# A change to a kernel

A Trainium2 kernel in raw Bass. Each change is traced through the code before it is run; then its result is given, and at the end why.

## The inputs

From the reference program:

~~~python
D_MODEL = 1024
BATCH = 1
SEQ = 512
DEPTH = 1
CHUNK = 64
N_LEFT_CHUNKS = 8
BAND = (N_LEFT_CHUNKS + 1) * CHUNK
HEAD_DIM = 64
N_HEADS_A = 8
N_HEADS_B = 8
WIDTH_A = N_HEADS_A * HEAD_DIM
WIDTH_B = N_HEADS_B * HEAD_DIM
POOL_WINDOWS = (2, 4, 8, 16)
N_POOL_GROUPS = len(POOL_WINDOWS)
POOL_GROUP_DIM = D_MODEL // 8
WIDTH_C = N_POOL_GROUPS * POOL_GROUP_DIM
N_BRANCHES = 3
MAX_REL_DIST = 2 * CHUNK
REL_TABLE = MAX_REL_DIST + CHUNK
D_FF = 2816
CONV_WIDTH = 3
Q_BLOCK = 128
EPS = 1e-6
IN_SIZES = (WIDTH_A, WIDTH_A, WIDTH_A, WIDTH_B, WIDTH_B, WIDTH_B, WIDTH_C,
            N_BRANCHES * D_MODEL)
IN_COLS = sum(IN_SIZES)
IN_SPLITS = [int(v) for v in np.cumsum(IN_SIZES)[:-1]]
kernel_name = "hybrid_chunk_causal_gated_branches"
_drawn_inputs = setup_inputs
def setup_inputs(seed: int = 0) -> dict:
    key = jax.random.key(seed)
    ks = jax.random.split(key, 20)
    f32 = jnp.float32
    n = lambda k, shape, s: jax.random.normal(k, shape, f32) * s
    L = DEPTH
    return {
        "x": n(ks[0], (BATCH, SEQ, D_MODEL), 1.0),
        "norm_mix": 1.0 + n(ks[1], (L, D_MODEL), 0.05),
        "w_in": n(ks[2], (L, D_MODEL, IN_COLS), D_MODEL ** -0.5),
        "b_gate": n(ks[3], (L, N_BRANCHES * D_MODEL), 0.1),
        "q_norm_a": 1.0 + n(ks[4], (L, HEAD_DIM), 0.05),
        "k_norm_a": 1.0 + n(ks[5], (L, HEAD_DIM), 0.05),
        "rel_bias_a": n(ks[6], (L, N_HEADS_A, REL_TABLE), 0.5),
        "w_pool": n(ks[7], (L, N_POOL_GROUPS, POOL_GROUP_DIM, POOL_GROUP_DIM), POOL_GROUP_DIM ** -0.5),
        "pool_scale": 1.0 + n(ks[8], (L, WIDTH_C), 0.1),
        "w_branch_a": n(ks[9], (L, WIDTH_A, D_MODEL), WIDTH_A ** -0.5),
        "w_branch_b": n(ks[10], (L, WIDTH_B, D_MODEL), WIDTH_B ** -0.5),
        "w_branch_c": n(ks[11], (L, WIDTH_C, D_MODEL), WIDTH_C ** -0.5),
        "w_out": n(ks[12], (L, D_MODEL, D_MODEL), D_MODEL ** -0.5),
        "norm_ffn": 1.0 + n(ks[13], (L, D_MODEL), 0.05),
        "w_up": n(ks[14], (L, D_MODEL, 2 * D_FF), D_MODEL ** -0.5),
        "conv_w": n(ks[15], (L, CONV_WIDTH, 2 * D_FF), CONV_WIDTH ** -0.5),
        "conv_b": n(ks[16], (L, 2 * D_FF), 0.02),
        "w_down": n(ks[17], (L, D_FF, D_MODEL), D_FF ** -0.5),
    }
def setup_inputs(seed=0):
    import zlib
    import numpy as np
    out = dict(_drawn_inputs(seed))
    spreads = {}
    factors = {'q_norm_a': 8.0, 'k_norm_a': 8.0, 'conv_b': 4.229}
    for name, (base, spread) in spreads.items():
        noise = np.random.default_rng([zlib.crc32(name.encode()), seed]).standard_normal(out[name].shape)
        drawn = base * np.exp(spread * noise) if base else spread * noise
        out[name] = __import__('jax').numpy.asarray(drawn.astype(out[name].dtype))
    for name, factor in factors.items():
        out[name] = (out[name] * factor).astype(out[name].dtype)
    return out
~~~

## The kernel

This version passes the check below. Parts that the changes do not touch are left out, as marked.

~~~python
import concourse.bass as bass
from concourse import mybir
from contextlib import ExitStack
FP32 = mybir.dt.float32
F32R = mybir.dt.float32r
ACT = mybir.ActivationFunctionType
ALU = mybir.AluOpType
P = 128
S = 512
TT = S // P
D = 1024
KD = D // P
HD = 64
PAIRS = 4
WB = 512
KB = WB // P
FF = 2816
KF = FF // P
# ... lines 19 to 21 left out
MASKED = -1e30
WINDOWS = (2, 4, 8, 16)
GROUPS = (3, 2, 1, 0)
UNIT = KD * P
# ... lines 26 to 28 left out
N_QK0 = 5
N_VB = 6
# ... lines 31 to 40 stand in the diff
PROJ = (0, 1)
HEAD = (5, 2)
# ... lines 43 to 50 left out
def build(nc, x, norm_mix, w_in, b_gate, q_norm_a, k_norm_a, rel_bias_a, w_pool, pool_scale,
          w_branch_a, w_branch_b, w_branch_c, w_out, norm_ffn, w_up, conv_w, conv_b, w_down, out):
    ctx = ExitStack()
    with ctx:
        def sb(name, shape, dt=FP32):
            return ctx.enter_context(nc.sbuf_tensor(name, shape, dt))
        def sem(name):
            return ctx.enter_context(nc.semaphore(name))
        def region(kb, *specs):
            with ExitStack() as scope:
                if kb:
                    scope.enter_context(nc.sbuf_tensor(f"below_{specs[0][0]}", [P, 256 * kb], FP32))
                return [scope.enter_context(nc.sbuf_tensor(n, s, d)) for n, s, d in specs]
        w_raw = sb("w_raw", [P, 2, UNIT])
        w_hi = sb("w_hi", [P, 2, UNIT], F32R)
        w_lo = sb("w_lo", [P, 2, UNIT], F32R)
        h_hi = sb("h_hi", [P, KD, S], F32R)
        h_lo = sb("h_lo", [P, KD, S], F32R)
        ident = sb("ident", [P, P])
# ... lines 70 to 84 left out
        CW0, CW1, BG, GM, GF = (0, 0), (0, 44), (0, 88), (0, 112), (0, 120)
        CW2, CB, PSC, GQ, GK = (1, 0), (1, 44), (1, 88), (1, 92), (1, 93)
        def pcol(where, i):
            t, c = where
            return par[:, t, c + i:c + i + 1] if isinstance(i, int) else par[:, t, bass.ds(i + c, 1)]
# ... lines 90 to 95 left out
        o_hi, o_lo, gates = region(0, ("o_hi", [P, 2 * KB, S], F32R), ("o_lo", [P, 2 * KB, S], F32R),
# ... lines 97 to 110 left out
        u_pad, = region(64, ("u_pad", [P, 4, 16 + S], FP32))
        win, = region(73, ("win", [P, 2, 16 + S], FP32))
        pl_hi, = region(80, ("pl_hi", [P, 2, S], F32R))
# ... lines 114 to 122 stand in the diff
        conv_in, conv_out, sg, r_ffn = region(
            92, ("conv_in", [P, 4, 2 + S], FP32), ("conv_out", [P, 4, S], FP32),
            ("sg", [P, 2, S], FP32), ("r_ffn", [P, S], FP32))
        raw_t, t_sum = region(16, ("raw_t", [P, 2, 2, WB], FP32), ("t_sum", [P, 4, WB], FP32))
        c1, c5, c6, u3 = region(16, ("c1", [P, 2, WB], FP32), ("c5", [P, 2, WB], FP32), ("c6", [P, 2, WB], FP32),
                                ("u3", [P, 2, WB], FP32))
        w_raw2, = region(76, ("w_raw2", [P, 2, UNIT], FP32))
        s13, = region(116, ("s13", [P, 2, S], FP32))
        sq_x1, r_hi, r_lo = region(132, ("sq_x1", [P, D], FP32), ("r_hi", [P, TT, P], F32R), ("r_lo", [P, TT, P], F32R))
# ... lines 132 to 137 stand in the diff
        gmix_landed, gmix_in_psum, gmix_ready = sem("gmix_landed"), sem("gmix_in_psum"), sem("gmix_ready")
# ... lines 139 to 145 stand in the diff
        par_in_psum, par_ready = sem("par_in_psum"), sem("par_ready")
        ssq_done, ln_done, exp0_done, tok_step, rstd_ready = (sem("ssq_done"), sem("ln_done"), sem("exp0_done"),
# ... lines 148 to 171 left out
        u_init, u_stored, win_step, pl_step, pl_ready = (sem("u_init"), sem("u_stored"), sem("win_step"),
                                                         sem("pl_step"), sem("pl_ready"))
        inv_step = sem("inv_step")
        win_ready = sem("win_ready")
        pl_hi_ready, pl_lo_ready, wp_hi_ready, wp_lo_ready = (sem("pl_hi_ready"), sem("pl_lo_ready"),
# ... lines 177 to 183 stand in the diff
            sem("x1_ssq"), sem("x1_ln"), sem("x1_exp"), sem("ffn_step"), sem("diag_ready"), sem("r_in_psum"),
# ... lines 185 to 188 left out
        raw_landed, t_step, t_ready, t_stored = sem("raw_landed"), sem("t_step"), sem("t_ready"), sem("t_stored")
        d_landed = [sem(f"d_landed{i}") for i in range(4)]
# ... lines 191 to 201 left out
        def r32(ap):
            return ap.bitcast(FP32)
        def own(h):
            return slice(HD * h, HD * h + HD)
        def segs():
# ... lines 207 to 212 stand in the diff
        win_v0 = win_c[:, 0:2, V_A * P:V_A * P + WB]
        wa_v, wb_v, wc_v = (w[0].rearrange("(k p) (j c) -> p k j c", p=P, c=P)
                            for w in (w_branch_a, w_branch_b, w_branch_c))
        wo_v = w_out[0].rearrange("(k p) (h c) -> p k h c", p=P, h=2)
# ... lines 217 to 222 stand in the diff
        d_wlo = [w_lo[:, :, :], h_lo[:, 0:4, :].rearrange("p (u k) c -> p u (k c)", u=2)]
        out_v = out[0].rearrange("(t p) (h d) -> p t h d", p=P, h=2)
        @block.sync
        def _(sp):
            def x_load(t, g):
                c = slice(g * WB, g * WB + WB)
                sp.dma_start(x_in[:, t, c], xw[:, t, c]).then_inc(x_landed[t][g], 16)
            def load(n, slot, halves):
                if not (isinstance(n, int) and n < 2):
                    sp.wait_ge(lo_ready, n - 1)
                for i, src in enumerate(halves):
                    k, c = src.shape[1], src.shape[-1]
                    dst = w_raw[:, slot, i * k * c:(i + 1) * k * c].rearrange("p (k c) -> p k c", k=k)
                    sp.dma_start(dst, src).then_inc(w_landed[slot], 16)
# ... lines 237 to 264 left out
            def slot(s, qj, kj):
# ... lines 266 to 279 left out
            sp.wait_ge(negmax_ready, 8 * TT)
            sp.dma_start(wp_raw[:, :, :], w_pool[0].rearrange("g c e -> c g e")).then_inc(wp_landed, 16)
            for i in range(2):
                cols(b + 4 + i, i, win_v, GATE + 14 + i)
            with sp.Fori(0, KD // 2) as mm:
                for i in range(2):
                    m = mm * 2 + i
                    n = mm * 6 + (N_MERGE + 3 * i)
# ... lines 288 to 321 stand in the diff
                pair_load(p + 1)
            up_units(NP - 1)
            sums_store(NP - 1)
            def down_load(m, e, u, first, halves):
                if first and e == 0:
                    sp.wait_ge(lo_ready, N_DOWN - 1 + u)
                elif not first:
                    sp.wait_ge(d_lo, m - 3)
                for i, (dst, src) in enumerate(halves):
                    sp.dma_start(dst, src).then_inc(d_landed[2 * e + u], 16)
# ... lines 332 to 338 stand in the diff
                                                      (unit_half(e, 1, 1), sums_v[:, bass.ds(step, 1), 1, :])])
            def load_y(p, e):
                m = p * 2 + 2 * NP
# ... lines 342 to 363 left out
        def _(pool):
# ... lines 365 to 397 left out
            for i, g in enumerate(GROUPS):
                w = WINDOWS[g]
                pool.wait_ge(u_stored, i + 1)
                src, width, n = u_pad[:, g, :], 1, 0
                if i >= 1:
                    pool.wait_ge(pl_ready, i)
                while width < w:
                    lo = 2 * width - 1
                    dst = win[:, n % 2, :]
                    ins = pool.tensor_tensor(dst[:, lo:16 + S], src[:, lo:16 + S],
                                             src[:, lo - width:16 + S - width], ALU.add)
                    src, width, n = dst, 2 * width, n + 1
                    if width < w:
                        step += 1
# ... lines 412 to 417 stand in the diff
            act = nc.scalar.activation
            def hi(n, slot):
                a.wait_ge(w_landed[slot], ((n // 2 + 1) * 32) if isinstance(n, int) else 0)
                if not (isinstance(n, int) and n < 2):
                    a.wait_ge(unit_done, n - 1)
                act(w_hi[:, slot, :], w_raw[:, slot, :], ACT.Copy).then_inc(hi_ready, 1)
            def hi_at(n, slot, half):
                a.wait_ge(w_landed[slot], half * 32 + 32)
                a.wait_ge(unit_done, n - 1)
                act(w_hi[:, slot, :], w_raw[:, slot, :], ACT.Copy).then_inc(hi_ready, 1)
# ... lines 428 to 669 left out
            hi(b + 7, 1)
# ... lines 671 to 706 stand in the diff
            a.wait_ge(x1_ln, 1)
            act(tok[:, 3, :], tok[:, 2, :], ACT.Exp, scale=-0.5).then_inc(x1_exp, 1)
# ... lines 709 to 711 left out
            act(r_ffn[:, :], ps[:, 4, :], ACT.Copy).then_inc(r_ready, 1)
            def up(jj, first, last=False, step=None):
                for i in range(2):
                    j = jj * 2 + i
                    n = jj * 4 + (N_UP + 2 * i)
                    for gv in range(2):
                        e = 2 * i + gv
                        if last and i == 1:
                            down_hi(gv, 0, gv, 0)
                            if gv == 1:
                                down_hi(2, 1, 0, 0)
                        elif not (first and e in (0, 2)):
                            hi_at(n + gv + 2, gv, jj * 2 + (N_UP // 2 + i + 1))
                        a.wait_ge(cin_ready, jj * 4 + (e + 1))
                        if not first:
                            a.wait_ge(act_ready, jj * 2 + (i - 1))
                        act(conv_out[:, e, :], conv_in[:, e, 2:2 + S], ACT.Identity, scale=pcol(CW2, j + KF * gv),
                            bias=pcol(CB, j + KF * gv)).then_inc(tap_init, 1)
                        if step is not None and e == 1:
                            a_hi_x(step, step)
                    if last and i == 1:
                        down_hi(3, 1, 1, 0)
                    if first and i == 0:
                        hi(N_UP + 4, 0)
# ... lines 736 to 742 stand in the diff
                    a.wait_ge(d_done, m - 3)
                act(d_whi[e][:, u, 0:wide], d_raw[e][:, u, 0:wide], ACT.Copy).then_inc(d_hi, 1)
            def a_hi_x(step, e):
# ... lines 746 to 748 left out
                act(a_hi[:, e, 0:S], act_sb[:, step * 2, :], ACT.Copy).then_inc(a_hi_ready, 1)
                act(a_hi[:, e, S:UNIT], s13[:, e, :], ACT.Copy).then_inc(a_hi_ready, 1)
# ... lines 751 to 767 left out
            up(NP - 1, False, last=True, step=1)
            with a.Fori(0, 4) as kk:
                prepare_x(kk * 2 + 2, 0, kk + 1)
# ... lines 771 to 777 stand in the diff
            act(c5[:, :, :], ps[:, 6:8, :], ACT.Copy).then_inc(c_ready, 1)
            down_hi(2 * NP + 2, 0, 0, 6)
            a.wait_ge(p_done, 2)
            act(c6[:, :, :], ps[:, 0:2, :], ACT.Copy).then_inc(c_ready, 1)
# ... lines 782 to 790 left out
        def _(d):
            v = nc.vector
            def lo(n, slot):
                d.wait_ge(hi_ready, n + 1)
                v.tensor_tensor(w_lo[:, slot, :], w_raw[:, slot, :], r32(w_hi[:, slot, :]), ALU.subtract)\
                    .then_inc(lo_ready, 1)
# ... lines 797 to 1102 left out
            oc_split_lo(0)
            oc_split_lo(1)
# ... lines 1105 to 1171 stand in the diff
            v.tensor_scalar(ms, tok[:, 0, :], -0.5 / D, -0.5 * EPS, ALU.mult, ALU.add).then_inc(ffn_step, 1)
            d.wait_ge(x1_exp, 1)
            d.wait_ge(ffn_step, 1)
            v.tensor_tensor(c, r, r, ALU.mult).then_inc(ffn_step, 1)
            d.wait_ge(ffn_step, 2)
            v.tensor_tensor(c, c, ms, ALU.mult).then_inc(ffn_step, 1)
            d.wait_ge(ffn_step, 3)
            v.scalar_tensor_tensor(out=r1, in0=c, scalar=1.5, in1=r, op0=ALU.add, op1=ALU.mult).then_inc(ffn_step, 1)
# ... lines 1180 to 1209 left out
            def up(jj, last=False, step=None):
                for i in range(2):
                    n = jj * 4 + (N_UP + 2 * i)
                    for gv in range(2):
                        conv_input(jj, i, gv)
                        if last and i == 1:
                            down_lo(gv, 0, gv)
                            if gv == 1:
                                down_lo(2, 1, 0)
                        else:
                            lo(n + gv + 2, gv)
                        taps(jj, i, gv)
                        if gv == 1:
                            gated(jj, i)
# ... lines 1224 to 1232 stand in the diff
                conv_input(0, 0, 0)
                lo(N_UP + 3, 1)
# ... lines 1235 to 1249 left out
            def s_x(step, e):
# ... lines 1251 to 1253 left out
                a11, a21, a22 = act_sb[:, step * 2, 0:HT], act_sb[:, step * 2, HT:S], act_sb[:, step * 2 + 1, HT:S]
# ... lines 1255 to 1265 left out
            def s4(p):
                a21, a12 = act_sb[:, p * 2, HT:S], act_sb[:, p * 2 + 1, 0:HT]
# ... lines 1268 to 1278 left out
            def prepare_y(p, e):
                m = p * 2 + 2 * NP
                s4(p)
                down_lo(m, e, 0)
# ... lines 1283 to 1289 stand in the diff
            down_lo(3, 1, 1)
            with d.Fori(0, 4) as kk:
                prepare_x(kk * 2 + 2, 0)
                prepare_x(kk * 2 + 3, 1)
# ... lines 1294 to 1301 stand in the diff
            d.wait_ge(d_done, 2 * NP)
            d.wait_ge(u_step, 1)
            v.tensor_tensor(u3[:, :, :], ps[:, 2:4, :], c6[:, :, :], ALU.add).then_inc(u_step, 1)
            prepare_y(4, 1)
            d.wait_ge(u_step, 2)
            v.tensor_tensor(rows_of(2, 1), rows_of(2, 1), u3[:, :, :], ALU.add).then_inc(u_step, 1)
# ... lines 1308 to 1327 left out
            for q in range(2):
                o = slice(q * HT, q * HT + HT)
                v.tensor_tensor(out_sb[:, 6, o], ps[:, 1, o], x1[:, 3, o], ALU.add).then_inc(out_ready, 1)
        @block.tensor
        def _(pe):
            mm3 = nc.tensor.matmul
            def product(dst, l_hi, l_lo, r_hi, r_lo, start, stop, **kw):
# ... lines 1335 to 1350 stand in the diff
                    mm3(ps[:, V_A_BANKS[0], :], ones_heads[:, :], h_lo[:, 0, :], start=True, stop=True)
# ... lines 1352 to 1355 left out
            nc.tensor.transpose(ps[:, 0, 0:KD], g_row[:, :], ident[0:KD, 0:KD]).then_inc(gmix_in_psum, 1)
# ... lines 1357 to 1365 left out
            def value_product(bank, k, t, c, slot):
                tk = slice(t * P, t * P + P)
# ... lines 1368 to 1536 left out
            def merge(mm, i, first):
# ... lines 1538 to 1558 left out
                pe.wait_ge(lo_ready, n + 3)
# ... lines 1560 to 1563 left out
                last.then_inc(unit_done, 1)
            merge(0, 0, True)
            merge(0, 1, True)
# ... lines 1567 to 1603 stand in the diff
                pe.wait_ge(diag_ready, 1)
                mm3(ps[:, 4, :], ones_all[:, :], r_lo[:, :, :], start=True, stop=False)
                mm3(ps[:, 4, :], ones_all[:, :], r_hi[:, :, :], start=False, stop=True).then_inc(r_in_psum, 1)
            def up(jj, first):
                for i in range(2):
                    for gv in range(2):
                        e = 2 * i + gv
# ... lines 1611 to 1617 stand in the diff
            def quarter(bank, e, a_at, u, h, start, stop, banks=False):
                c = slice(h * WB, h * WB + WB)
                for i in range(2):
                    tk = slice(a_at * HT + i * P, a_at * HT + i * P + P)
# ... lines 1622 to 1671 left out
def kernel(**inputs):
# ... lines 1673 to 1678 left out
    for name in _INS:
        a = _np.ascontiguousarray(inputs[name])
        arrays[f"in_{name}_dram"] = a
        args.append(nc.dram_tensor(f"in_{name}_dram", a.shape, _mybir.dt.from_np(a.dtype), kind="ExternalInput").ap())
    args.append(nc.dram_tensor("out_0_dram", (1, S, D), _mybir.dt.float32, kind="ExternalOutput").ap())
# ... lines 1684 to 1686 left out
~~~

## The check

Each version is built for the chip and then run in the instruction-level simulator with its race detector on. The run must end, and the outputs must be finite and agree with the reference within bounds. A version can fail by a data race, a semaphore race, a deadlock, NaN or inf, wrong values, a read of memory that it has not written, or a refusal by the build. The simulator fills memory that was never written with NaN and refuses most reads of bytes that still belong to an earlier tile. The race detector takes semaphore waits and drains, with what follows from them, as order. Queue order serves between TensorE's matmuls and transposes, except in the row-tile case below; on another engine it does not order a compute instruction's write after an earlier compute instruction's read, whatever the distance. It also counts as data races, when nothing orders them, two engines on one PSUM bank and 32-partition quadrant, reads included; two matmuls from different row tiles of one tiling mode into one bank and quadrant; and two Pool instructions in which different Q7 cores both read or both write the same 16 partitions, the cores being counted from each operand's start partition. A wait on an engine's compute instruction covers its earlier compute instructions. Most reads of SBUF or PSUM bytes last written under another tensor's name are refused, padding included.

## Change 1, to the kernel above

~~~diff
--- before.py
+++ after.py
@@ -31,10 +31,14 @@
 N_SLOT = 10
 N_MERGE = N_SLOT + 4 * 8 + 2
 N_OUT = N_MERGE + 3 * KD
-N_UP = N_OUT + KD
+N_UP = N_OUT
 N_DOWN = N_UP + 2 * KF
 NP = KF // 2
 HT = S // 2
+NO = KD // 2
+MX = 7 * HT
+H2_ORDER = (4, 5, 6, 7, 0, 1, 2, 3)
+H2_BANK = (2, 3, 6, 7, 0, 1, 4, 5)
 S_OFF = (896, 1024, 512, 0)
 T_OFF = (0, 512, 1024, 896)
 SCORES = 1280
@@ -114,9 +118,14 @@
         wp_hi, wp_lo, wp_raw = region(89, ("wp_hi", [P, 4, P], F32R), ("wp_lo", [P, 4, P], F32R),
                                       ("wp_raw", [P, 4, P], FP32))
         pl_lo, pl = region(96, ("pl_lo", [P, 2, S], F32R), ("pl", [P, S], FP32))
-        x_re, m_hi, m_lo, oc_hi, oc_lo = region(
-            64, ("x_re", [P, TT, D], FP32), ("m_hi", [P, KD, S], F32R), ("m_lo", [P, KD, S], F32R),
-            ("oc_hi", [P, KB, S], F32R), ("oc_lo", [P, KB, S], F32R))
+        wraw_o, wsum_o = region(64, ("wraw_o", [P, 2, 2, WB], FP32), ("wsum_o", [P, 4, WB], FP32))
+        mx_hi01, mx_lo01 = region(80, ("mx_hi01", [P, 2, MX], F32R), ("mx_lo01", [P, 2, MX], F32R))
+        mx_hi23, mx_lo23 = region(32, ("mx_hi23", [P, 2, 8 * HT], F32R), ("mx_lo23", [P, 2, 8 * HT], F32R))
+        w_raw2o, = region(108, ("w_raw2o", [P, 2, UNIT], FP32))
+        oc_hi, oc_lo = region(112, ("oc_hi", [P, KB, S], F32R), ("oc_lo", [P, KB, S], F32R))
+        mp, mst = region(128, ("mp", [P, 2, S], FP32), ("mst", [P, 4 * HT], FP32))
+        o1, o5, o7, o_u2 = region(128, ("o1", [P, 2, WB], FP32), ("o5", [P, 2, WB], FP32), ("o7", [P, 2, WB], FP32),
+                                  ("o_u2", [P, 2, WB], FP32))
         mg, = region(136, ("mg", [P, 4, S], FP32))
         x1, = region(0, ("x1", [P, TT, D], FP32))
         act_sb, = region(32, ("act", [P, KF, S], FP32))
@@ -132,6 +141,7 @@
         a_hi, a_lo = region(124, ("a_hi", [P, 2, UNIT], F32R), ("a_lo", [P, 2, UNIT], F32R))
         out_sb, = region(92, ("out_sb", [P, 8, S], FP32))
         ps = ctx.enter_context(nc.psum_tensor("ps", [P, 8, S], FP32))
+        out_sums_dram = nc.dram_tensor("out_sums", (NO, P, 4 * WB), FP32, kind="Internal").ap()
         sums_dram = nc.dram_tensor("down_sums", (NP, P, 4 * WB), FP32, kind="Internal").ap()
         frow_dram = nc.dram_tensor("rel_bias_rows", (8, REL_ROW), FP32, kind="Internal").ap()
         x_landed = [[sem(f"x_landed{t}_{g}") for g in range(2)] for t in range(TT)]
@@ -139,7 +149,12 @@
         rows_landed, rel_landed, bias_landed, frow_stored = (sem("rows_landed"), sem("rel_landed"),
                                                              sem("bias_landed"), sem("frow_stored"))
         wp_landed = sem("wp_landed")
-        xre_landed = sem("xre_landed")
+        x1_landed = sem("x1_landed")
+        ow_hi, ow_lo, ow_done = sem("ow_hi"), sem("ow_lo"), sem("ow_done")
+        mst_step, mst_ready, mx_hi_ready, mx_lo_ready = (sem("mst_step"), sem("mst_ready"), sem("mx_hi_ready"),
+                                                         sem("mx_lo_ready"))
+        op_kept, x1_step = sem("op_kept"), sem("x1_step")
+        set_landed, set_stored = sem("set_landed"), sem("set_stored")
         w_landed = [sem("w_landed0"), sem("w_landed1")]
         hi_ready, lo_ready, unit_done = sem("hi_ready"), sem("lo_ready"), sem("unit_done")
         const_step, const_ready, rows_zero = sem("const_step"), sem("const_ready"), sem("rows_zero")
@@ -177,7 +192,6 @@
                                                               sem("wp_hi_ready"), sem("wp_lo_ready"))
         mix_done, oc_hi_ready, oc_lo_ready = sem("mix_done"), sem("oc_hi_ready"), sem("oc_lo_ready")
         sig_ab, sig_c, mg_step, mg_ready = sem("sig_ab"), sem("sig_c"), sem("mg_step"), sem("mg_ready")
-        m_hi_ready, m_lo_ready = sem("m_hi_ready"), sem("m_lo_ready")
         x1_acc, x1_ready, x1_t_done, h2_hi, h2_lo = (sem("x1_acc"), sem("x1_ready"), sem("x1_t_done"), sem("h2_hi"),
                                                      sem("h2_lo"))
         x1_ssq, x1_ln, x1_exp, ffn_step, diag_ready, r_in_psum, r_ready = (
@@ -207,6 +221,10 @@
             return [(qt, S_OFF[qt], P * (qt + 1)) for qt in (3, 2, 1, 0)]
         def seg2(qt):
             return S_OFF[qt] + (0, 1, 2, 3)[(3, 2, 0, 1).index(qt)]
+        def factors(buf01, buf23, p):
+            return buf01[:, p, :] if p < 2 else buf23[:, p - 2, 0:MX]
+        def rows_of(t, h):
+            return x1[:, t:t + 2, h * S:h * S + S]
         xw = x[0].rearrange("(t p) d -> p t d", p=P)
         win_v = w_in[0].rearrange("(k p) (j c) -> p k j c", p=P, c=P)
         win_c = w_in[0].rearrange("(k p) c -> p k c", p=P)
@@ -217,6 +235,8 @@
         wu_v = w_up[0].rearrange("(k p) (j c) -> p k j c", p=P, c=P)
         wd_v = w_down[0].rearrange("(q k p) (h c) -> p q k h c", k=2, p=P, h=2)
         sums_v = sums_dram.rearrange("q p (j c) -> p q j c", c=WB)
+        out_sums_v = out_sums_dram.rearrange("q p (j c) -> p q j c", c=WB)
+        o_raw = [w_raw[:, :, :], w_raw2o[:, :, :]]
         act_pairs = act_sb[:, :, :].rearrange("p (q k) c -> p q (k c)", k=2)
         d_raw = [w_raw[:, :, :], w_raw2[:, :, :]]
         d_whi = [w_hi[:, :, :], h_hi[:, 0:4, :].rearrange("p (u k) c -> p u (k c)", u=2)]
@@ -288,34 +308,61 @@
                     load(n, i, [wa_v[:, :, m, :], wb_v[:, :, m, :]])
                     cols(n + 1, 1 - i, win_v, m + (GATE + 2 * KD))
                     load(n + 2, i, [wc_v[:, 0:2, m, :], wc_v[:, 2:4, m, :]])
-            sp.wait_ge(pl_ready, 4)
-            sp.dma_start(x_re[:, :, :], xw).then_inc(xre_landed, 16)
             def pair_load(p):
                 sp.dma_start(raw_t[:, :, :, :].rearrange("p (o k) h c -> p o k (h c)", o=1),
                              wd_v[:, bass.ds(p, 1), :, :, :].rearrange("p o k h c -> p o k (h c)")).then_inc(raw_landed, 16)
             def sums_store(p):
-                sp.wait_ge(t_ready, p + 1)
+                sp.wait_ge(t_ready, p + (NO + 1))
                 sp.dma_start(sums_v[:, bass.ds(p, 1), :, :],
                              t_sum[:, :, :].rearrange("p (o j) c -> p o j c", o=1)).then_inc(t_stored, 16)
-            def out_units(k0):
-                for k in (k0, k0 + 1):
-                    load(N_OUT + k, k % 2, [wo_v[:, k:k + 1, h, :] for h in range(2)])
-            out_units(0)
-            out_units(2)
-            sp.wait_ge(unit_done, N_OUT)
-            pair_load(0)
-            out_units(4)
-            sums_store(0)
-            pair_load(1)
-            out_units(6)
-            sums_store(1)
+            def out_load(m, halves):
+                s, u = m // 2, m % 2
+                if m < 2:
+                    sp.wait_ge(lo_ready, N_OUT - 1 + u)
+                elif m == 3:
+                    sp.wait_ge(unit_done, N_OUT)
+                elif m > 3:
+                    sp.wait_ge(ow_lo, m - 3)
+                for dst, src in halves:
+                    sp.dma_start(dst, src).then_inc(d_landed[2 * (s % 2) + u], 16)
+            def out_half(m, i):
+                return o_raw[m // 2 % 2][:, m % 2:m % 2 + 1, i * WB:i * WB + WB]
+            def out_x(p, u):
+                m = 2 * p + u
+                sp.wait_ge(t_stored, 16 * p + 16)
+                if u == 0:
+                    out_load(m, [(out_half(m, 0), wo_v[:, 2 * p:2 * p + 1, 0, :]),
+                                 (out_half(m, 1), out_sums_v[:, p:p + 1, 0, :])])
+                else:
+                    out_load(m, [(out_half(m, 0), out_sums_v[:, p:p + 1, 2, :]),
+                                 (out_half(m, 1), out_sums_v[:, p:p + 1, 1, :])])
+            def out_y(p):
+                m = 2 * NO + 2 * p
+                out_load(m, [(out_half(m, h), wo_v[:, 2 * p + 1:2 * p + 2, h, :]) for h in range(2)])
+                out_load(m + 1, [(o_raw[p % 2][64 * r:64 * r + 64, 1:2, 0:WB],
+                                  out_sums_v[64 * r:64 * r + 64, p:p + 1, 3, :]) for r in range(2)])
+            out_x(1, 0)
+            out_x(0, 0)
+            out_x(0, 1)
+            out_x(1, 1)
+            for p in (2, 3):
+                for u in range(2):
+                    out_x(p, u)
+            sp.dma_start(x1[:, :, :], xw).then_inc(x1_landed, 16)
+            out_y(0)
             pair_load(2)
-            def up_units(p):
+            for p in range(1, NO):
+                out_y(p)
+            def up_units(p, first=False):
                 for i in range(2):
+                    if first and i == 0:
+                        sp.wait_ge(ow_lo, 4 * NO - 3)
                     cols(p * 4 + (N_UP + 2 * i), 0, wu_v, p * 2 + i)
+                    if first and i == 0:
+                        sp.wait_ge(ow_lo, 4 * NO - 2)
                     cols(p * 4 + (N_UP + 2 * i + 1), 1, wu_v, p * 2 + (KF + i))
-            with sp.Fori(0, 2) as p:
-                up_units(p)
+            up_units(0, first=True)
+            up_units(1)
             with sp.Fori(2, NP - 1) as p:
                 up_units(p)
                 sums_store(p)
@@ -332,7 +379,10 @@
             def unit_half(e, u, i):
                 return d_raw[e][:, u:u + 1, i * WB:i * WB + WB]
             def load_x(step, e, first=False):
-                sp.wait_ge(t_stored, step * 16 + 16)
+                if first:
+                    sp.wait_ge(set_stored, 16 * (NO + 1 + step))
+                else:
+                    sp.wait_ge(t_stored, step * 16 - 16)
                 down_load(step * 2, e, 0, first, [(unit_half(e, 0, 0), wd_v[:, bass.ds(step, 1), 0, 0, :]),
                                                   (unit_half(e, 0, 1), sums_v[:, bass.ds(step, 1), 0, :])])
                 down_load(step * 2 + 1, e, 1, first, [(unit_half(e, 1, 0), sums_v[:, bass.ds(step, 1), 2, :]),
@@ -412,6 +462,15 @@
                         ins.then_inc(win_step, 1)
                         pool.wait_ge(win_step, step)
                 ins.then_inc(win_ready, 1)
+            pool.wait_ge(pl_ready, 4)
+            for q in range(NO + 2):
+                if q < NO:
+                    rows_q, sums_q = wo_v[:, 2 * q:2 * q + 2, :, :], out_sums_v[:, q:q + 1, :, :]
+                else:
+                    rows_q, sums_q = wd_v[:, q - NO, :, :, :], sums_v[:, q - NO:q - NO + 1, :, :]
+                pool.dma_start(wraw_o[:, :, :, :], rows_q).then_inc(set_landed, 16)
+                pool.wait_ge(t_ready, q + 1)
+                pool.dma_start(sums_q, wsum_o[:, :, :].rearrange("p (o j) c -> p o j c", o=1)).then_inc(set_stored, 16)
         @block.scalar
         def _(act_e):
             a = act_e
@@ -671,36 +730,78 @@
             oc_split_hi(2)
             oc_split_hi(3)
             a.wait_ge(gate_stored, 2 * KD)
-            with a.Fori(0, KD // 2) as mm:
-                for i in range(2):
-                    m = mm * 2 + i
-                    n = mm * 6 + (N_MERGE + 3 * i)
-                    h3 = mm * 3
-                    for br in range(2):
-                        g = gates[:, m + KD * br, :]
-                        last = act(g, g, ACT.Sigmoid)
-                    last.then_inc(sig_ab, 1)
-                    hi_at(n + 2, i, h3 + ((N_MERGE + 3 * i + 2) // 2))
-                    hi_at(n + 3, 1 - i, h3 + ((N_MERGE + 3 * i + 3) // 2))
-                    a.wait_ge(unit_done, n + 2)
-                    act(mg[:, 3, :], ps[:, 4 * i + 2, :], ACT.Sigmoid, bias=pcol(BG, m + 2 * KD)).then_inc(sig_c, 1)
-                    hi_at(n + 4, i, h3 + ((N_MERGE + 3 * i + 4) // 2))
-                    a.wait_ge(mg_ready, m + 1)
-                    act(m_hi[:, m, :], mg[:, 0, :], ACT.Copy).then_inc(m_hi_ready, 1)
+            def out_hi(m):
+                s, u = m // 2, m % 2
+                wide = WB if m >= 2 * NO and u == 1 else UNIT
+                a.wait_ge(d_landed[2 * (s % 2) + u], (m // 4 + 1) * 32)
+                if m < 4:
+                    a.wait_ge(unit_done, N_OUT if m == 1 else N_OUT - 1)
+                else:
+                    a.wait_ge(ow_done, m - 3)
+                act(d_whi[s % 2][:, u, 0:wide], o_raw[s % 2][:, u, 0:wide], ACT.Copy).then_inc(ow_hi, 1)
+            def factors_hi(p):
+                a.wait_ge(mst_ready, p + 1)
+                dst = factors(mx_hi01, mx_hi23, p)
+                act(dst[:, 0:HT], mp[:, 0, 0:HT], ACT.Copy)
+                act(dst[:, HT:5 * HT], mst[:, :], ACT.Copy)
+                act(dst[:, 5 * HT:MX], mp[:, 1, :], ACT.Copy).then_inc(mx_hi_ready, 1)
+            for m in range(KD):
+                i, n, last_m = m % 2, N_MERGE + 3 * m, m == KD - 1
+                for br in range(2):
+                    g = gates[:, m + KD * br, :]
+                    last = act(g, g, ACT.Sigmoid)
+                last.then_inc(sig_ab, 1)
+                hi(n + 2, i)
+                if last_m:
+                    out_hi(0)
+                else:
+                    hi(n + 3, 1 - i)
+                a.wait_ge(unit_done, n + 2)
+                if m:
+                    a.wait_ge(mg_ready, m)
+                act(mg[:, 3, :], ps[:, 4 * i + 2, :], ACT.Sigmoid, bias=pcol(BG, m + 2 * KD)).then_inc(sig_c, 1)
+                if last_m:
+                    out_hi(1)
+                else:
+                    hi(n + 4, i)
+                if m >= 2 and i == 0:
+                    factors_hi(m // 2 - 1)
             a.preload_act_table_set("natural_log_exp_and_others")
             def x1_square(t):
-                a.wait_ge(x1_ready, t + 1 if t < TT - 1 else TT + 1)
+                a.wait_ge(x1_ready, 3 if t < 2 else t + 2)
                 act(sq_x1[:, :], x1[:, t, :], ACT.Square, accum_out=tok[:, 0, t:t + 1]).then_inc(x1_ssq, 1)
                 a.wait_ge(x1_ssq, t + 1)
-            for u in range(2, KD):
-                hi(N_OUT + u, u % 2)
+            def kept(dst, bank):
+                act(dst[:, :, :], ps[:, bank:bank + 2, :], ACT.Copy).then_inc(op_kept, 1)
+            def h2_split_hi(j):
+                k = H2_ORDER[j]
+                a.wait_ge(x1_t_done, j + 1)
+                act(h_hi[:, k, :], ps[:, H2_BANK[k], :], ACT.Copy, scale=pcol(GF, k)).then_inc(h2_hi, 1)
+            for m in (2, 3, 4):
+                out_hi(m)
+            factors_hi(NO - 1)
+            for m in range(5, 10):
+                out_hi(m)
+            a.wait_ge(x1_acc, 1)
+            a.wait_ge(mx_lo_ready, NO)
+            kept(o1, 0)
+            a.wait_ge(ow_done, 2 * NO - 1)
+            kept(o5, 2)
+            out_hi(10)
+            a.wait_ge(ow_done, 2 * NO)
+            kept(o7, 6)
+            for m in range(11, 4 * NO):
+                out_hi(m)
+            a.wait_ge(ow_done, 4 * NO - 3)
             hi(N_UP, 0)
+            a.wait_ge(ow_done, 4 * NO - 2)
+            hi(N_UP + 1, 1)
             x1_square(0)
+            for j in range(4):
+                h2_split_hi(j)
             x1_square(1)
-            hi(N_UP + 1, 1)
-            for k in range(KD):
-                a.wait_ge(x1_t_done, k + 1)
-                act(h_hi[:, k, :], ps[:, k, :], ACT.Copy, scale=pcol(GF, k)).then_inc(h2_hi, 1)
+            for j in range(4, KD):
+                h2_split_hi(j)
             x1_square(2)
             x1_square(3)
             act(tok[:, 2, :], tok[:, 0, :], ACT.Ln, scale=1.0 / D, bias=eps[:, :]).then_inc(x1_ln, 1)
@@ -736,7 +837,7 @@
                     a.wait_ge(conv_done, jj * 4 + (2 * i + 1))
                     act(sg[:, i, :], conv_out[:, 2 * i, :], ACT.Silu).then_inc(sg_ready, 1)
             def down_hi(m, e, u, use, wide=UNIT):
-                a.wait_ge(d_landed[2 * e + u], use * 32 + 32)
+                a.wait_ge(d_landed[2 * e + u], use * 32 + (32 * NO + 32))
                 if isinstance(m, int) and m < 4:
                     a.wait_ge(unit_done, N_DOWN - 1 if m == 0 else N_DOWN)
                 else:
@@ -771,7 +872,7 @@
                 prepare_x(kk * 2 + 3, 1, kk + 1)
             prepare_x(10, 0, 5)
             prepare_y(0, 1, 5)
-            a.wait_ge(t_stored, NP * 16)
+            a.wait_ge(t_stored, (NP - 2) * 16)
             a.wait_ge(p_done, 1)
             act(c1[:, :, :], ps[:, 4:6, :], ACT.Copy).then_inc(c_ready, 1)
             a.wait_ge(d_done, 2 * NP - 1)
@@ -1105,67 +1206,116 @@
             lo(b + 7, 1)
             oc_split_lo(2)
             oc_split_lo(3)
-            def merge(mm, i, first):
-                m = mm * 2 + i
-                n = mm * 6 + (N_MERGE + 3 * i)
-                bank = 4 * i
-                gm = [gates[:, m + KD * br, :] for br in range(2)]
+            def sums_first(raw, sums):
+                v.tensor_tensor(sums[:, 0:2, :], raw[:, :, 1, :], raw[:, 0, :, :], ALU.subtract).then_inc(t_step, 1)
+            def sums_second(q, raw, sums):
+                d.wait_ge(t_step, q * 2 + 1)
+                v.tensor_tensor(sums[:, 2, :], raw[:, 1, 1, :], sums[:, 0, :], ALU.subtract).then_inc(t_step, 1)
+                d.wait_ge(t_step, q * 2 + 2)
+                v.tensor_tensor(sums[:, 3, :], raw[:, 1, 0, :], sums[:, 2, :], ALU.subtract).then_inc(t_ready, 1)
+            def set_of_sums(q):
+                d.wait_ge(set_landed, q * 16 + 16)
+                if q:
+                    d.wait_ge(set_stored, q * 16)
+                sums_first(wraw_o, wsum_o)
+                sums_second(q, wraw_o, wsum_o)
+            def out_lo(m):
+                s, u = m // 2, m % 2
+                wide = WB if m >= 2 * NO and u == 1 else UNIT
+                d.wait_ge(ow_hi, m + 1)
+                v.tensor_tensor(d_wlo[s % 2][:, u, 0:wide], o_raw[s % 2][:, u, 0:wide], r32(d_whi[s % 2][:, u, 0:wide]),
+                                ALU.subtract).then_inc(ow_lo, 1)
+            def factor_sums(p):
+                a11, a21, a12, a22 = mp[:, 0, 0:HT], mp[:, 0, HT:S], mp[:, 1, 0:HT], mp[:, 1, HT:S]
+                s2, s1, s3, s4 = (mst[:, q * HT:q * HT + HT] for q in range(4))
+                d.wait_ge(mg_ready, 2 * p + 2)
+                v.tensor_tensor(s1, a21, a22, ALU.add)
+                v.tensor_tensor(s3, a11, a21, ALU.subtract).then_inc(mst_step, 1)
+                d.wait_ge(mst_step, 2 * p + 1)
+                v.tensor_tensor(s2, s1, a11, ALU.subtract).then_inc(mst_step, 1)
+                d.wait_ge(mst_step, 2 * p + 2)
+                v.tensor_tensor(s4, a12, s2, ALU.subtract).then_inc(mst_ready, 1)
+            def factors_lo(p):
+                d.wait_ge(mx_hi_ready, p + 1)
+                dst, h = factors(mx_lo01, mx_lo23, p), factors(mx_hi01, mx_hi23, p)
+                v.tensor_tensor(dst[:, 0:HT], mp[:, 0, 0:HT], r32(h[:, 0:HT]), ALU.subtract)
+                v.tensor_tensor(dst[:, HT:5 * HT], mst[:, :], r32(h[:, HT:5 * HT]), ALU.subtract)
+                v.tensor_tensor(dst[:, 5 * HT:MX], mp[:, 1, :], r32(h[:, 5 * HT:MX]), ALU.subtract).then_inc(mx_lo_ready, 1)
+            for m in range(KD):
+                i, n, bank, last_m = m % 2, N_MERGE + 3 * m, 4 * (m % 2), m == KD - 1
                 lo(n + 2, i)
-                if not first:
-                    d.wait_ge(m_lo_ready, m)
                 d.wait_ge(sig_ab, m + 1)
                 d.wait_ge(unit_done, n + 1)
-                v.tensor_tensor(mg[:, 0, :], ps[:, bank, :], gm[0], ALU.mult)
-                v.tensor_tensor(mg[:, 1, :], ps[:, bank + 1, :], gm[1], ALU.mult).then_inc(mg_step, 1)
+                if m:
+                    d.wait_ge(mg_ready, m)
+                v.tensor_tensor(mg[:, 0, :], ps[:, bank, :], gates[:, m, :], ALU.mult)
+                v.tensor_tensor(mg[:, 1, :], ps[:, bank + 1, :], gates[:, m + KD, :], ALU.mult).then_inc(mg_step, 1)
                 d.wait_ge(mg_step, m * 3 + 1)
                 v.tensor_tensor(mg[:, 0, :], mg[:, 0, :], mg[:, 1, :], ALU.add).then_inc(mg_step, 1)
-                lo(n + 3, 1 - i)
+                if last_m:
+                    out_lo(0)
+                else:
+                    lo(n + 3, 1 - i)
+                if m >= 2 and i == 0:
+                    factors_lo(m // 2 - 1)
                 d.wait_ge(sig_c, m + 1)
                 d.wait_ge(unit_done, n + 3)
                 v.tensor_tensor(mg[:, 2, :], ps[:, bank + 3, :], mg[:, 3, :], ALU.mult).then_inc(mg_step, 1)
                 d.wait_ge(mg_step, m * 3 + 3)
-                v.tensor_tensor(mg[:, 0, :], mg[:, 0, :], mg[:, 2, :], ALU.add).then_inc(mg_ready, 1)
-                lo(n + 4, i)
-                d.wait_ge(m_hi_ready, m + 1)
-                at = m
-                v.tensor_tensor(m_lo[:, at, :], mg[:, 0, :], r32(m_hi[:, at, :]), ALU.subtract).then_inc(m_lo_ready, 1)
-            merge(0, 0, True)
-            merge(0, 1, False)
-            with d.Fori(1, KD // 2) as mm:
-                merge(mm, 0, False)
-                merge(mm, 1, False)
-            def sums_first(p):
-                d.wait_ge(raw_landed, p * 16 + 16)
-                if not (isinstance(p, int) and p == 0):
-                    d.wait_ge(t_stored, p * 16)
-                v.tensor_tensor(t_sum[:, 0:2, :], raw_t[:, :, 1, :], raw_t[:, 0, :, :], ALU.subtract).then_inc(t_step, 1)
-            def sums_second(p):
-                d.wait_ge(t_step, p * 2 + 1)
-                v.tensor_tensor(t_sum[:, 2, :], raw_t[:, 1, 1, :], t_sum[:, 0, :], ALU.subtract).then_inc(t_step, 1)
-                d.wait_ge(t_step, p * 2 + 2)
-                v.tensor_tensor(t_sum[:, 3, :], raw_t[:, 1, 0, :], t_sum[:, 2, :], ALU.subtract).then_inc(t_ready, 1)
-            for u in range(2, KD):
-                lo(N_OUT + u, u % 2)
-                if u in (3, 5):
-                    sums_first((u - 3) // 2)
-                    sums_second((u - 3) // 2)
+                if m >= 2:
+                    d.wait_ge(mx_lo_ready, m // 2)
+                v.tensor_tensor(mp[:, i, :], mg[:, 0, :], mg[:, 2, :], ALU.add).then_inc(mg_ready, 1)
+                if last_m:
+                    out_lo(1)
+                else:
+                    lo(n + 4, i)
+                if i == 1 and not last_m:
+                    factor_sums(m // 2)
+                if 1 <= m <= NO + 2:
+                    set_of_sums(m - 1)
+            out_lo(2)
+            out_lo(3)
+            factor_sums(NO - 1)
+            out_lo(4)
+            factors_lo(NO - 1)
+            for m in range(5, 10):
+                out_lo(m)
+            d.wait_ge(op_kept, 1)
+            d.wait_ge(x1_acc, 2)
+            v.tensor_tensor(o_u2[:, :, :], ps[:, 4:6, :], o1[:, :, :], ALU.add).then_inc(x1_step, 1)
+            out_lo(10)
+            d.wait_ge(x1_landed, 16)
+            d.wait_ge(x1_step, 1)
+            v.tensor_tensor(rows_of(2, 1), rows_of(2, 1), o_u2[:, :, :], ALU.add).then_inc(x1_step, 1)
+            out_lo(11)
+            d.wait_ge(op_kept, 2)
+            d.wait_ge(x1_step, 2)
+            v.tensor_tensor(rows_of(2, 1), rows_of(2, 1), o5[:, :, :], ALU.add).then_inc(x1_step, 1)
+            out_lo(12)
+            d.wait_ge(op_kept, 3)
+            d.wait_ge(x1_step, 3)
+            v.tensor_tensor(rows_of(2, 1), rows_of(2, 1), o7[:, :, :], ALU.add).then_inc(x1_ready, 1)
+            out_lo(13)
+            v.tensor_tensor(rows_of(0, 1), rows_of(0, 1), o_u2[:, :, :], ALU.add).then_inc(x1_step, 1)
+            out_lo(14)
+            v.tensor_tensor(rows_of(2, 0), rows_of(2, 0), o_u2[:, :, :], ALU.add).then_inc(x1_step, 1)
+            out_lo(15)
             lo(N_UP, 0)
-            d.wait_ge(xre_landed, 16)
-            for t in range(TT - 1):
-                d.wait_ge(x1_acc, t + 1)
-                v.tensor_tensor(x1[:, t, :].rearrange("p (h c) -> p h c", h=2), ps[:, 2 * t:2 * t + 2, :],
-                                x_re[:, t, :].rearrange("p (h c) -> p h c", h=2), ALU.add).then_inc(x1_ready, 1)
-            for h in range(2):
-                c = slice(h * S, h * S + S)
-                if h == 0:
-                    d.wait_ge(x1_acc, TT)
-                else:
-                    d.wait_ge(unit_done, N_OUT + KD)
-                v.tensor_tensor(x1[:, TT - 1, c], ps[:, 6 + h, :], x_re[:, TT - 1, c], ALU.add).then_inc(x1_ready, 1)
             lo(N_UP + 1, 1)
-            for k in range(KD):
-                d.wait_ge(h2_hi, k + 1)
-                v.scalar_tensor_tensor(out=h_lo[:, k, :], in0=ps[:, k, :], scalar=pcol(GF, k), in1=r32(h_hi[:, k, :]),
+            d.wait_ge(x1_acc, 3)
+            v.tensor_tensor(rows_of(0, 0), rows_of(0, 0), ps[:, 0:2, :], ALU.add).then_inc(x1_ready, 1)
+            d.wait_ge(ow_done, 4 * NO - 1)
+            d.wait_ge(x1_step, 5)
+            v.tensor_tensor(rows_of(0, 1), rows_of(0, 1), ps[:, 2:4, :], ALU.add).then_inc(x1_ready, 1)
+            for t in (2, 3):
+                if t == 2:
+                    d.wait_ge(x1_acc, 4)
+                else:
+                    d.wait_ge(ow_done, 4 * NO)
+                v.tensor_tensor(x1[:, t, 0:S], x1[:, t, 0:S], ps[:, t + 4, :], ALU.add).then_inc(x1_ready, 1)
+            for j, k in enumerate(H2_ORDER):
+                d.wait_ge(h2_hi, j + 1)
+                v.scalar_tensor_tensor(out=h_lo[:, k, :], in0=ps[:, H2_BANK[k], :], scalar=pcol(GF, k), in1=r32(h_hi[:, k, :]),
                                        op0=ALU.mult, op1=ALU.subtract).then_inc(h2_lo, 1)
             ms, r, c, r1 = (tok[:, i, :] for i in (1, 3, 4, 5))
             d.wait_ge(x1_ssq, TT)
@@ -1224,9 +1374,12 @@
                         if step is not None and (i, gv) == (0, 0):
                             s_x(step, step)
                         if not last and (i, gv) == (0, 1):
-                            sums_first(jj + 1)
+                            d.wait_ge(raw_landed, jj * 16)
+                            if not (isinstance(jj, int) and jj == 1):
+                                d.wait_ge(t_stored, jj * 16 - 16)
+                            sums_first(raw_t, t_sum)
                         if not last and (i, gv) == (1, 0):
-                            sums_second(jj + 1)
+                            sums_second(jj + (NO + 1), raw_t, t_sum)
                         if step is not None and (i, gv) == ((0, 1) if last else (1, 1)):
                             a_lo_x(step, step)
             def up_first():
@@ -1283,7 +1436,8 @@
                 a_lo_y(p, e)
                 down_lo(m + 1, e, 1, WB)
             up_first()
-            with d.Fori(1, NP - 2) as jj:
+            up(1)
+            with d.Fori(2, NP - 2) as jj:
                 up(jj)
             up(NP - 2, step=0)
             up(NP - 1, last=True, step=1)
@@ -1294,8 +1448,6 @@
             prepare_x(10, 0)
             for p in range(3):
                 prepare_y(p, (p + 1) % 2)
-            def rows_of(t, h):
-                return x1[:, t:t + 2, h * S:h * S + S]
             d.wait_ge(c_ready, 3)
             v.tensor_tensor(c6[:, :, :], c6[:, :, :], c1[:, :, :], ALU.add).then_inc(u_step, 1)
             prepare_y(3, 0)
@@ -1335,16 +1487,16 @@
                 mm3(dst, l_hi, r_lo, start=start, stop=False, **kw)
                 mm3(dst, l_hi, r_hi, start=False, stop=False, **kw)
                 return mm3(dst, l_lo, r_hi, start=False, stop=stop, **kw)
-            def tile_of(n, slot, bank, channels_ready=None, midway=None, midway_at=KD // 2):
+            def tile_of(n, slot, bank, channels_ready=None, midway=None, midway_at=KD // 2, order=range(KD)):
                 pe.wait_ge(lo_ready, n + 1)
-                for k in range(KD):
+                for j, k in enumerate(order):
                     c = slice(k * P, k * P + P)
                     if channels_ready is not None:
-                        pe.wait_ge(channels_ready, k + 1)
-                    if midway is not None and k == midway_at:
+                        pe.wait_ge(channels_ready, j + 1)
+                    if midway is not None and j == midway_at:
                         midway()
                     last = product(ps[:, bank, :], w_hi[:, slot, c], w_lo[:, slot, c], h_hi[:, k, :], h_lo[:, k, :],
-                                   k == 0, k == KD - 1)
+                                   j == 0, j == KD - 1)
                 last.then_inc(unit_done, 1)
             def warm(i):
                 for _ in range(WARM[i]):
@@ -1567,37 +1719,64 @@
             with pe.Fori(1, KD // 2) as mm:
                 merge(mm, 0, False)
                 merge(mm, 1, False)
-            def out_unit(k, slot, first=False, last=False):
-                pe.wait_ge(lo_ready, k + (N_OUT + 1))
-                pe.wait_ge(m_lo_ready, k + 1)
-                for b8 in range(8):
-                    t, h = b8 // 2, b8 % 2
-                    if first and b8 == 4:
-                        pe.wait_ge(mg_ready, KD)
-                    tk, c = slice(t * P, t * P + P), slice(h * S, h * S + S)
-                    done = product(ps[:, b8, :], m_hi[:, k, tk], m_lo[:, k, tk], w_hi[:, slot, c], w_lo[:, slot, c],
-                                   first, last)
-                    if last and (h == 1 or t == TT - 1) and b8 < 7:
-                        done.then_inc(x1_acc, 1)
-                done.then_inc(unit_done, 1)
+            def out_quarter(p, bank, at, e, u, h, start, stop, **kw):
+                f_hi, f_lo, c = factors(mx_hi01, mx_hi23, p), factors(mx_lo01, mx_lo23, p), slice(h * WB, h * WB + WB)
+                each = []
+                for i in range(2):
+                    tk = slice(at * HT + i * P, at * HT + i * P + P)
+                    each.append(product(ps[:, bank + i, :], f_hi[:, tk], f_lo[:, tk], d_whi[e][:, u, c], d_wlo[e][:, u, c],
+                                        start, stop, **kw))
+                return each
             pe.wait_ge(mg_ready, KD - 1)
-            for k in range(KD):
-                out_unit(k, k % 2, first=k == 0, last=k == KD - 1)
+            for p in range(NO):
+                start, stop, e = p == 0, p == NO - 1, p % 2
+                pe.wait_ge(mx_lo_ready, p + 1)
+                pe.wait_ge(ow_lo, 2 * p + 1)
+                first = out_quarter(p, 0, 0, e, 0, 0, start, stop)
+                if stop:
+                    first[1].then_inc(x1_acc, 1)
+                out_quarter(p, 2, 2, e, 0, 1, start, stop)[1].then_inc(ow_done, 1)
+                pe.wait_ge(ow_lo, 2 * p + 2)
+                if start:
+                    pe.wait_ge(mg_ready, KD)
+                sixth = out_quarter(p, 4, 1, e, 1, 0, start, stop)
+                if stop:
+                    sixth[1].then_inc(x1_acc, 1)
+                out_quarter(p, 6, 3, e, 1, 1, start, stop)[1].then_inc(ow_done, 1)
+            for p in range(NO):
+                start, stop, e, m = p == 0, p == NO - 1, p % 2, 2 * NO + 2 * p
+                pe.wait_ge(ow_lo, m + 1)
+                if start:
+                    pe.wait_ge(op_kept, 1)
+                second = out_quarter(p, 0, 5, e, 0, 0, False, stop, skip_group_check=True)
+                if stop:
+                    second[1].then_inc(x1_acc, 1)
+                if start:
+                    pe.wait_ge(op_kept, 2)
+                out_quarter(p, 2, 4, e, 0, 1, False, stop, skip_group_check=True)[1].then_inc(ow_done, 1)
+                pe.wait_ge(ow_lo, m + 2)
+                if start:
+                    pe.wait_ge(op_kept, 3)
+                fourth = out_quarter(p, 6, 6, e, 1, 0, False, stop, skip_group_check=True)
+                if stop:
+                    fourth[0].then_inc(x1_acc, 1)
+                fourth[1].then_inc(ow_done, 1)
             def x1_transposes(t, k0, k1):
                 for k in range(k0, k1):
-                    last = nc.tensor.transpose(ps[:, k, t * P:t * P + P], x1[:, t, k * P:k * P + P], ident[:, :])
+                    last = nc.tensor.transpose(ps[:, H2_BANK[k], t * P:t * P + P], x1[:, t, k * P:k * P + P], ident[:, :])
                 return last
             pe.wait_ge(x1_ready, 2)
-            x1_transposes(0, 0, 4)
-            x1_transposes(1, 0, 4)
+            x1_transposes(2, 4, KD)
+            x1_transposes(3, 4, KD)
             pe.wait_ge(x1_ready, 3)
-            x1_transposes(2, 0, 4)
-            pe.wait_ge(x1_ready, 4)
+            for k in range(4, KD):
+                x1_transposes(0, k, k + 1)
+                x1_transposes(1, k, k + 1).then_inc(x1_t_done, 1)
+            for t in range(2):
+                x1_transposes(t, 0, 2)
+            pe.wait_ge(x1_ready, 5)
             for k in range(4):
-                x1_transposes(3, k, k + 1).then_inc(x1_t_done, 1)
-            pe.wait_ge(x1_ready, 5)
-            for k in range(4, KD):
-                for t in range(TT):
+                for t in (2, 3) if k < 2 else range(TT):
                     last = x1_transposes(t, k, k + 1)
                 last.then_inc(x1_t_done, 1)
             def spread_r():
@@ -1611,7 +1790,8 @@
                         if not first:
                             pe.wait_ge(cin_ready, jj * 4 + (e - 3))
                         tile_of(jj * 4 + (N_UP + e), gv, e, channels_ready=h2_lo if first and e == 0 else None,
-                                midway=spread_r if first and e == 1 else None, midway_at=KD - 2)
+                                midway=spread_r if first and e == 1 else None, midway_at=KD - 1,
+                                order=H2_ORDER if first and e == 0 else range(KD))
             up(0, True)
             with pe.Fori(1, KF // 2) as jj:
                 up(jj, False)
~~~

### Trace

1. The diff in order.
- Constants: `N_UP = N_OUT` (no `load` units for the out projection), plus `NO = 4`, `MX = 1792`, `H2_ORDER`, `H2_BANK`.
- Regions: `x_re`, `m_hi`, `m_lo` go. New are `wraw_o`/`wsum_o` at 64, `mx_*01` at 80, `mx_*23` at 32, `w_raw2o` at 108, `mp`/`mst` and `o1`..`o_u2` at 128; `oc_*` stays at 112.
- DRAM `out_sums`. New semaphores include `ow_*`, `mst_*`, `mx_*`, `set_landed`, `set_stored`, `x1_landed`.
- SP: `out_load`, `out_x`, `out_y`; `sums_store` threshold `p + (NO + 1)`; pair loads start at 2; `load_x` waits changed.
- Pool: six DMA load/store pairs for the sums.
- ACT: merge unrolled, with `out_hi`, `factors_hi`, `kept`, `h2_split_hi`; `down_hi` and final `t_stored` thresholds shifted.
- DVE: merge unrolled, sums, factor splits, x1 assembly, reordered h2 split.
- PE: `tile_of` order, `out_quarter`, transposes by `H2_BANK`.

2. Numbers. N_MERGE = 10 + 32 + 2 = 44, N_OUT = 44 + 24 = 68 = N_UP, N_DOWN = 68 + 44 = 112, NP = 11. The last merge trip m = 7 has n = 65, so units go up to 67. `hi(n+3)` would be unit 68, and `out_hi(0)` replaces it. DVE's `out_lo(0)` replaces `lo(68)` likewise. The unit counts close.

3. Layout in KiB. `wraw_o` 64 to 72, `wsum_o` 72 to 80, `mx_hi01` 80 to 94, `mx_lo01` 94 to 108, `w_raw2o` 108 to 116, `oc_hi` 112 to 120, `oc_lo` 120 to 128, `mp` 128 to 132, `mst` 132 to 136, `mg` 136 to 144. `mx_hi23` is 32 to 48 and `mx_lo23` 48 to 64, over `gates`. Does `w_raw2o` clobber `oc_hi`? Its half u = 1 (112 to 116) is m = 3, and `out_load` gives that `sp.wait_ge(unit_done, N_OUT)`, after every merge unit. Closed. Half u = 0 (108 to 112) lies below `oc_hi`.

4. Pool's pairs. After `pl_ready >= 4`, q = 0 loads `wraw_o` with `set_landed` 16. DVE at m = 1 runs `set_of_sums(0)`: it waits `set_landed >= 16`, then increments `t_step` to 1, `t_step` to 2 and `t_ready` to 1. Pool waits `t_ready >= 1` and stores with
`.then_inc(set_stored, 16)`.
q = 1 reloads `wraw_o` only after `t_ready` 1, whose instruction is the last reader. DVE waits `set_stored >= 16` before rewriting `wsum_o`. At q = 5, m = 6, `set_landed` is 96 and `set_stored` reaches 96. This chain can run to its end: four stores into `out_sums`, two into `down_sums`.

5. Who reads those stores back? SP's `out_x(p, u)` reads `out_sums_v[:, p:p+1, ...]`, and the line in front of it is
`sp.wait_ge(t_stored, 16 * p + 16)`.
Pool's stores raise `set_stored`, not `t_stored`. The question is whether anything raises `t_stored` before SP gets there.

6. Writers of `t_stored`. The printed one is `sums_store(p)`, on SP itself: `sp.wait_ge(t_ready, p + (NO + 1))`, then a DMA with `.then_inc(t_stored, 16)`. It is called in `with sp.Fori(2, NP - 1) as p:` and once as `sums_store(NP - 1)`. The old calls `sums_store(0)` and `sums_store(1)` are deleted. All nine remaining calls (p = 2 to 10) come after the `out_x` calls in SP's own program.

7. Could an omitted line raise it? The printed thresholds settle the count. ACT's wait on it is `a.wait_ge(t_stored, (NP - 2) * 16)` = 144 = 9 × 16, exactly the nine SP stores. It was `NP * 16` when there were eleven. DVE at jj = 2 waits `t_stored >= 16`, meaning the p = 2 store alone. `load_x` was split in the same spirit: its first form uses `set_stored >= 16 * (NO + 1 + step)` (80 for step 0, matching Pool's fifth store), and its other form uses `t_stored >= step * 16 - 16`. The two semaphores are separate `sem(...)` objects. Before the change, `t_stored` guarded t_sum reuse at `p * 16`, which an extra increment would have broken. No early increment is in evidence.

8. SP by hand. After the merge loads it calls `out_x(1, 0)`: `wait_ge(t_stored, 32)` with the semaphore at 0. SP's program is in order, so the first `sums_store` cannot be issued until this wait passes. The wait therefore depends on a later instruction of the same sequencer. Pool's `set_stored` reaching 32 does not help.

9. Spread of the stall. `d_landed[0]` is raised by `out_x(0, 0)`, which is never issued. ACT at m = 7 runs `out_hi(0)` and waits `d_landed[0] >= 32`, so it stops. DVE then stops in `out_lo(0)` at `ow_hi >= 1`. PE's last merge needs `sig_c` for m = 7 downstream, and its out loop waits `mg_ready >= KD - 1` = 7. That value arrives from m = 6, so PE goes on to p = 0: `mx_lo_ready >= 1` passes, since `factors_lo(0)` ran at m = 2, and `ow_lo >= 1` does not. SP, ACT, DVE and PE are all parked.

10. Is some other failure met before that point, in the merge phase? ACT's rewrite of `mg[:, 3, :]` waits `mg_ready >= m`, the increment on the add that follows its reader. DVE's `mp[:, i, :]` rewrite at m = 2 waits `mx_lo_ready >= 1`, after `factors_lo(0)`, which itself follows ACT's reads through `mx_hi_ready`. `factor_sums(0)` reads `mp` after `mg_ready >= 2`; `s2` waits `mst_step` 1 and `s4` waits `mst_step` 2. `mst` is rewritten by `factor_sums(1)` after `factors_lo(0)`, whose completion the `mx_lo_ready` wait covers. `wraw_o` over `u_pad` follows `pl_ready >= 4`, past the last window sum. All closed. What last held 128 to 136 and 108 to 112 is in omitted lines and is not judged.

11. Operands of the new out code. `out_quarter` contracts over 128 rows into one 512-column bank per matmul, which the Trainium skill's PSUM page allows. The second phase adds onto banks 0 to 3, 6 and 7 with `start=False`, so it accumulates where bits were set in the first phase. This stays legal but is never reached.

12. Weighing. The wait of step 8 cannot be met on any schedule: no printed instruction ahead of it raises `t_stored`, and the only printed producers stand behind it on the same sequencer. Nothing printed in the merge phase fails sooner. The forecast is a hang: SP stops at `sp.wait_ge(t_stored, 16 * p + 16)` in `out_x(1, 0)`, and ACT, DVE and PE stop behind it.

Verdict before the run: it deadlocks (chance of passing: 2 in 100).

### Result

The version deadlocked.

~~~text
DeadlockException: Deadlock detected!
simulate(): machine quiescent with 30 timeline(s) still parked — deadlock:
  core 0 I-1543: parked on SemWait { wait: SyncWait { sync_type: semaphore, id: 236, ant_name: Some("d_landed0"), wait_mode: sem_ge_imm, wait_value: Some(32), wait_reg: None }, receive_overhead_ns: 4 }
  core 0 I-2931: parked on SemWait { wait: SyncWait { sync_type: semaphore, id: 117, ant_name: Some("ow_hi"), wait_mode: sem_ge_imm, wait_value: Some(1), wait_reg: None }, receive_overhead_ns: 7 }
  core 0 I-366: parked on SemWait { wait: SyncWait { sync_type: semaphore, id: 235, ant_name: Some("t_stored"), wait_mode: sem_ge_imm, wait_value: Some(32), wait_reg: None }, receive_overhead_ns: 0 }
  core 0 I-5251: parked on SemWait { wait: SyncWait { sync_type: semaphore, id: 118, ant_name: Some("ow_lo"), wait_mode: sem_ge_imm, wait_value: Some(1), wait_reg: None }, receive_overhead_ns: 29 }
[cut]
~~~

## Trying a fix

Steps 5 to 8 found it: I-366 is SP at `t_stored` >= 32 in `out_x(1, 0)`. I-1543 (`d_landed0` >= 32), I-2931 (`ow_hi` >= 1) and I-5251 (`ow_lo` >= 1) are step 9's followers. Pool stores these sums, so the wait belongs on `set_stored`. The list is cut.

~~~diff
--- before.py
+++ after.py
@@ -330,5 +330,5 @@
             def out_x(p, u):
                 m = 2 * p + u
-                sp.wait_ge(t_stored, 16 * p + 16)
+                sp.wait_ge(set_stored, 16 * p + 16)
                 if u == 0:
                     out_load(m, [(out_half(m, 0), wo_v[:, 2 * p:2 * p + 1, 0, :]),
~~~

Pool's store q raises `set_stored` to 16 * (q + 1), and DVE's wait on each store keeps the stores in order, so 32 covers `out_x(1, 0)`. Those sums are made at m = 1 to 4, before unit 68 is needed, so no cycle remains. The later `t_stored` waits count the nine SP stores and stay. The risk is the out phase, which never ran: reused regions, bank order and the sum algebra, partly resting on omitted lines. Chance of passing: 77 in 100.

The patched version failed with a data race.

~~~text
RaceCondition: Single-core race (core 0)
WRITE(act) without proper synchronization with prior op READ(wsum_o) that updates set_stored to 96, but this WRITE only waited on set_stored >= 80. The prior op is SDMA packets on SWDGE queue 0 (qPoolDynamic) engines 0,1,2,3,4,5,6,7,8,9,10,11,12,13,14,15 (#20 on engine 0).
Prior Instruction I-846 :  PL DMACopy wait:S[t_ready]>=6 out=[dt.float32@down_sums_set+262144:[[2048, 128], [1, 2048]]] in=[dt.float32@wsum_o_set:[[2048, 128], [1, 2048]]] queue=qPoolDynamic mode=Copy oob_is_err=True cce_op=AluOpType.bypass single_packet=False ant_dge_precooked=False  update:S[set_stored]+=16
Current Instruction I-3352 : DVE TensorTensor wait:S[conv_done]>=42 out=[dt.float32@act_set+10240:[[11264, 128], [1, 512]]] in=[dt.float32@sg_set:[[1024, 128], [1, 512]], dt.float32@conv_out_set+512:[[2048, 128], [1, 512]]] op=AluOpType.mult  update:S[act_ready]++1
~~~

### A second try, on top of the first

The first fault is gone: the run passes the out projection, and a fault that the deadlock hid now shows. The READ is Pool's store q = 5 (I-846, `t_ready` >= 6) of `wsum_o`, at 72 to 80 KiB. The WRITE is DVE's I-3352 into `act`, which spans 32 to 76. Offset 10240 is row 20, at 72 to 74; `conv_done` >= 42 is jj = 10, i = 0. Row 21 takes 74 to 76. Only `set_stored` >= 80 reaches DVE, through its own wait at q = 5; the last store raises 96. The new `wsum_o` region set this off. DVE has to see 96 before `up(NP - 1, ...)`, which writes both rows. Bytes 76 to 80 go to `w_raw2`, whose first load, likely step 1, already waits for 96.

~~~diff
--- before.py
+++ after.py
@@ -1441,4 +1441,5 @@
                 up(jj)
             up(NP - 2, step=0)
+            d.wait_ge(set_stored, 16 * (NO + 2))
             up(NP - 1, last=True, step=1)
             down_lo(3, 1, 1)
~~~

The wait for 16 * 6 = 96 covers the sixth store, and it stands before the first writes of rows 20 and 21. Pool's store needs `t_ready` 6, which DVE gives at m = 6 of the merge, so the wait adds no cycle. Rows 16 to 19 lie over `wraw_o`, whose last load DVE has waited for through `set_landed`. What remains is a race in the last trips or the down projection, or wrong sums. Chance of passing: 82 in 100.

The patched version passed the check.

The last run passed, so both waits together satisfy the check; the patched version was not run on a chip. The patch cures both faults: each wait is for a store that the program has to finish first. DVE gains one wait, in front of `up(NP - 1, last=True, step=1)`; the change itself stays whole. Placing `conv_done` >= 42 at jj = 10, i = 0, placing `w_raw2`'s first load at step 1 and taking `up(NP - 1, ...)` for the first writer of rows 20 and 21 rested on left-out lines.

## Why change 1 failed

The rule of the first fault comes from the code: a wait is hopeless when its only raisers stand behind it on the same queue. Before the change `x_re` was loaded from `xw`, and the projection read back no stored sums. The Trainium skill's page on hangs lists unsatisfiable semaphore waits as a cause, so a chip would hang too (not run).

The second fault has its own rule: a DMA store may still be reading its source until its completion count is full. The last store too has to be waited for, directly or through another wait, before another engine writes those bytes through another tensor. DVE's waits at q = 1 to 5 each cover the store before, so none of them covers the sixth.

Before the change the sums were stored from `t_sum`, at 24 to 32 KiB. That lies below `act`, which starts at 32, so no such wait was needed there before the writes of `act`. The Trainium skill's DMA page says that only the full increment means that all data has landed; a store that is still reading when `act` is written could send wrong sums to `sums_dram`.

The trace in hindsight. The forecast of the hang was right. Steps 5 to 8 decided it, with step 6 counting nine stores (eight in the `Fori`, one after it) and step 8 giving the wait for 32.

Step 9 has one false clause: "PE's last merge needs `sig_c` for m = 7 downstream". ACT parks in `out_hi(0)` before it raises that `sig_c`, yet a wait on `ow_lo` >= 1, likely PE's, was reached. In the printed lines `sig_c` is awaited by DVE.

Step 7 inferred from thresholds that no left-out line raises `t_stored` early. The parked wait shows that it had not reached 32.

The trace missed the race that the hang hid. Step 4 followed `set_stored` to 96 but did not ask who waits for 96 before `act` covers `wsum_o`, and step 3 did not set the new regions against `act`. Step 10 looked only at the merge phase. Its doubt about 128 to 136 and 108 to 112 is settled under the check: the patched version writes both and passed.

To carry over. When a change moves the stores of a buffer to another engine with a new completion semaphore, check that every read-back is ordered after that semaphore's count, by its own wait or through another. Then check that no wait can be met only by an increment issued later on its own queue. Last, check that whoever next writes the stored buffer's bytes, under any name, is ordered after the last store's full count.
